# A change to a kernel

A Trainium2 kernel in raw Bass. Each change is traced through the code before it is run; then its result is given, and at the end why.

## The inputs

From the reference program:

~~~python
D_MODEL = 1024
BATCH = 1
SEQ = 512
DEPTH = 1
CHUNK = 64
Q_BLOCK = 128
TOKEN_BLOCK = 128
EPS = 1e-6
SB_HEADS = 8
SB_HEAD_DIM = 64
SB_WIDTH = SB_HEADS * SB_HEAD_DIM
MLA_HEADS = 8
MLA_NOPE_DIM = 64
MLA_ROPE_DIM = 32
MLA_QK_DIM = MLA_NOPE_DIM + MLA_ROPE_DIM
MLA_V_DIM = 64
MLA_Q_RANK = 384
MLA_KV_RANK = 256
MLA_WIDTH = MLA_HEADS * MLA_V_DIM
ROPE_THETA = 10000.0
MIX_WIDTH = SB_WIDTH + MLA_WIDTH
IN_SPLITS = (SB_WIDTH, 2 * SB_WIDTH, 3 * SB_WIDTH,
             3 * SB_WIDTH + MLA_Q_RANK,
             3 * SB_WIDTH + MLA_Q_RANK + MLA_KV_RANK)
IN_PROJ_WIDTH = 3 * SB_WIDTH + MLA_Q_RANK + MLA_KV_RANK + MLA_ROPE_DIM
PEER_HEADS = 8
PEER_N_KEYS = 128
PEER_N_EXPERTS = PEER_N_KEYS * PEER_N_KEYS
PEER_KEY_DIM = 256
PEER_HALF_DIM = PEER_KEY_DIM // 2
PEER_TOPK = 16
HEAD_DIM = 64
N_HEADS = D_MODEL // HEAD_DIM
ML_HEADS = N_HEADS // 4
FOX_HEADS = (N_HEADS - ML_HEADS) // 2
MOBA_HEADS = N_HEADS - ML_HEADS - FOX_HEADS
FOX_W = FOX_HEADS * HEAD_DIM
def setup_inputs(seed=0):
    out = dict(first_inputs(seed))
    for name, value in second_inputs(seed + 1).items():
        if name != "x":
            out[name + "_2"] = value
    return out
def setup_inputs(seed=0):
    import zlib
    import numpy as np
    out = dict(_drawn_inputs(seed))
    spreads = {}
    factors = {'attn_norm': 2.718,
     'cq_norm': 5.819,
     'ckv_norm': 3.772,
     'q_norm': 5.11,
     'k_norm': 5.144,
     'sb_out_norm': 5.322,
     'mla_out_norm': 5.332,
     'ffn_norm': 8.0,
     'peer_w_q': 5.248,
     'peer_sub_keys': 5.24,
     'peer_u': 5.77,
     'peer_v': 5.215,
     'b_ada_2': 7.261,
     'norm1_g_2': 8.0,
     'norm2_g_2': 22.819,
     'fox_f_bias_2': 25.389,
     'fox_q_g_2': 23.049,
     'fox_k_g_2': 25.532,
     'ml_conv_b_2': 64.0,
     'ml_i_bias_2': 64.0,
     'ml_f_bias_2': 43.493,
     'ml_h_g_2': 64.0,
     'moba_q_g_2': 24.601,
     'moba_k_g_2': 22.799,
     'ml_conv_w_2': 6.075}
    for name, (base, spread) in spreads.items():
        noise = np.random.default_rng([zlib.crc32(name.encode()), seed]).standard_normal(out[name].shape)
        drawn = base * np.exp(spread * noise) if base else spread * noise
        out[name] = __import__('jax').numpy.asarray(drawn.astype(out[name].dtype))
    for name, factor in factors.items():
        out[name] = (out[name] * factor).astype(out[name].dtype)
    return out
~~~

## The kernel

This version passes the check below. Parts that the changes do not touch are left out, as marked.

~~~python
from contextlib import ExitStack
import math
import numpy as np
import concourse.bass as bass
import concourse.mybir as mybir
F32 = mybir.dt.float32
F32R = mybir.dt.float32r
BF16 = mybir.dt.bfloat16
I32 = mybir.dt.int32
U32 = mybir.dt.uint32
ALU = mybir.AluOpType
ACT = mybir.ActivationFunctionType
AX = mybir.AxisListType.X
ds = bass.ds
P = 128
T = 512
TB = T // P
D = 1024
KD = D // P
EPS = 1e-6
MASKED = -1e30
SB_H, HD = 8, 64
SB_W = SB_H * HD
MLA_H, NOPE, ROPE, MLA_QK, MLA_V = 8, 64, 32, 96, 64
# ... lines 25 to 28 left out
PH, PK, PN, PD = 8, 16, 128, 128
# ... lines 30 to 43 left out
def program(nc, a, out):
    with ExitStack() as ctx:
# ... lines 46 to 50 left out
        def sem(name):
            return ctx.enter_context(nc.semaphore(name))
        psum = [ctx.enter_context(nc.psum_tensor(f"bank{i}", [P, 512], F32)) for i in range(2)]
        h_ps = ctx.enter_context(nc.psum_tensor("h_ps", [P, D], F32))
# ... lines 55 to 57 left out
        rows, rows_r = sb_twin("rows", [P, TB, D])
        hT, hT_r = sb_twin("hT", [P, KD, T])
        ident = sb("ident", [P, P])
# ... lines 61 to 76 left out
        stat = sb("stat", [P, 2, TB])
        rstd = sb("rstd", [P, 2, TB])
        ARENA = 38000
        arena_at = nc.sbuf_base
        arena = sb("arena", [P, ARENA])
# ... lines 82 to 94 left out
        at, place = 0, {}
# ... lines 96 to 102 left out
        def col(name, k):
            return vec[:, place[name][0] + k:place[name][0] + k + 1]
# ... lines 105 to 118 left out
        def counts_from_zero(sems):
            with nc.Block() as block:
                @block.gpsimd
                def _(pool):
                    for s in sems:
                        pool.sem_clear(s)
        norm_sems = [sem("norm_" + n) for n in ("squared", "mean_ready", "rstd_ready", "normed", "turned", "evacuated")]
        def norm_T(tag, src, segments, dst, dstT, gain_cols=None, shift_cols=None, gain_row=None,
                   ready=None, loads=None, scratch=None, pool_part=None, parts=None,
                   pe_first=None, dve_first=None, tbs=range(TB)):
# ... lines 129 to 136 left out
                    def _(sync):
                        loads(sync)
                if pool_part:
                    @block.gpsimd
                    def _(pool):
                        pool_part(pool)
# ... lines 143 to 211 left out
        attention_sems = [sem("att_" + n) for n in ("staged", "q_turned", "k_turned", "q_ready", "k_ready", "scores", "half",
                                           "ready_for_exp", "probs_ready", "probs_turned", "turned_out", "summed", "stored")]
        def attention(tag, kind, heads, K, scratch, stage, q_gain, k_gain, v, dst, mask, kbias=None,
                      decay=None, qk_T=None, loads=None):
# ... lines 216 to 239 left out
                    def _(sync):
                        loads(sync)
# ... lines 242 to 281 left out
                    def turn_probs(h, tb):
                        pe.wait_ge(probs_ready, TB * h + tb + 1 + AHEAD)
                        pe.wait_ge(turned_out, TB * h + tb + 1 + deep)
                        for j in range(tb + 1):
                            ins = nc.tensor.transpose(t_ps[tb % 2][:, j * P:(j + 1) * P],
                                                      probs[:, tb % 2, j * P:(j + 1) * P], ident[:, :])
                        ins.then_inc(turned, 1)
# ... lines 289 to 529 left out
        R = 6
        GT = 2 * P
        U_RING, V_RING, DIAG, Q_T, SC = 0, R * D, 2 * R * D, 2 * R * D + R * P, 2 * R * D + R * P + 2 * GT
        W_Q = SC + 2 * PH * 2 * PN
        KEYS_T = W_Q + KD * 2 * PD
        TK = KEYS_T + 2 * PH * PN
        PROJ_SB = TK + 1740
        Q_UP = PROJ_SB + TB * 3 * SB_W
# ... lines 538 to 549 left out
        ffn_gain = sb("ffn_gain", [P, D])
# ... lines 551 to 564 left out
        vec_loaded, vec_zeroed = sem("vec_loaded"), sem("vec_zeroed")
        pos_loaded, pos_float, pos_turned, gain_loaded = sem("pos_loaded"), sem("pos_float"), sem("pos_turned"), sem("gain_loaded")
        const_ready, vec_turned, vec_ready = sem("const_ready"), sem("vec_turned"), sem("vec_ready")
# ... lines 568 to 676 left out
            def _(act):
                act.wait_ge(angles, 2)
                nc.scalar.activation(sin[:, :, :].rearrange("p b j -> p (b j)"), ang[:, 3, :], ACT.Sin)
                nc.scalar.activation(cos[:, :, :].rearrange("p b j -> p (b j)"), ang[:, 4, :], ACT.Sin)
                act.wait_ge(vec_ready, 1)
                c0, n = place["c_2"]
                nc.scalar.activation(silu_c[:, :], vec[:, c0:c0 + n], ACT.Silu)
# ... lines 684 to 752 left out
            def _(act):
                for i, (c0, n) in enumerate(in_tiles):
                    for tb in range(TB):
                        act.wait_ge(in_summed, TB * i + tb + 1)
                        dst = proj_sb[:, tb, c0:c0 + n] if i < 4 else proj_lat[:, tb, c0 - CQ0:c0 - CQ0 + n]
                        nc.scalar.copy(dst, psum[(TB * i + tb) % 7][:, 0:n]).then_inc(in_copied, 1)
# ... lines 759 to 771 left out
        hT_flat = hT[:, :, :].rearrange("p k t -> p (k t)")
# ... lines 773 to 795 left out
            def _(sync):
                sync.dma_start(key_rows, a["peer_sub_keys"][0].rearrange("c h n d -> n (c h) d")).then_inc(keys_loaded, 16)
                for t in range(ADA_EARLY + 2, ADA_TILES):
                    load_ada(sync, t)
            @block.vector
            def _(dve):
                for t in range(ADA_EARLY, ADA_TILES):
                    ada_weigh(dve, t)
# ... lines 804 to 839 left out
            def _(pe):
                pe.wait_ge(keys_loaded, 16)
                for g in range(4):
                    for i in range(4):
                        ins = nc.tensor.transpose(psum[g][:, i * PN:(i + 1) * PN], key_rows[:, 4 * g + i, :], ident[:, :])
                    ins.then_inc(keys_turned, 1)
                for t in range(ADA_EARLY, ADA_TILES):
                    ada_turn(pe, t)
# ... lines 848 to 916 left out
        def after(engine, count, n):
            if n > 0:
# ... lines 919 to 925 stand in the diff
        def att_places(group, gap, offsets, sb_kT, mla_kT, sb_qT, mla_qT, s_ps, t_ps, o_ps, k_ps, q_ps, scratch, shared):
# ... lines 927 to 938 left out
        def due(p, slot, stage):
            at = slot - p.offsets[stage]
            u = at // p.gap
            return u + p.group * UNITS if at % p.gap == 0 and 0 <= u < UNITS else None
        def head_due(p, slot, lead):
            at = slot + lead
            n = at // (2 * p.gap)
            return n + p.group * UNITS // 2 if at % (2 * p.gap) == 0 and 0 <= n < UNITS // 2 else None
# ... lines 947 to 950 left out
        def turn_q(p, pe, head):
            kind, h, _, _, _ = head_bufs(p, head)
            K = MLA_QK if kind else HD
# ... lines 954 to 961 left out
        def turn_k(p, pe, head):
            kind, h, _, _, _ = head_bufs(p, head)
            K = MLA_QK if kind else HD
# ... lines 965 to 971 left out
        def copy_q(p, act, head):
            kind, h, n, qT, _ = head_bufs(p, head)
            K = MLA_QK if kind else HD
            act.wait_ge(pads_zeroed, p.group + 1)
            act.wait_ge(q_turned, head + 1)
            after(act, scored, 2 * (head - n) + 2)
            nc.scalar.activation(qT[0:K, :], p.q_ps[0:K, 0:GT], ACT.Copy,
                                 scale=gains[0:K, 0:1] if kind else float(HD) ** -0.5).then_inc(q_ready, 1)
        def copy_k(p, dve, head):
            kind, h, n, _, kT = head_bufs(p, head)
            K = MLA_QK if kind else HD
# ... lines 983 to 1049 left out
        def copy_probs(p, engine, copy, u):
            kind, h, tb, n = unit_of(p, u)
            engine.wait_ge(turned, u + 1)
            after(engine, summed, u)
            copy(p.probsT[:, 0:n], p.t_ps[:, 0:n]).then_inc(turned_out, 1)
# ... lines 1055 to 1064 left out
        def store_out(p, dve, u):
# ... lines 1066 to 1073 left out
            else:
                nc.vector.tensor_copy(rows[:, tb, h * HD:(h + 1) * HD], p.o_ps).then_inc(stored, 1)
        hT_of = [hT_flat[:, g * KD * GT:(g + 1) * KD * GT].rearrange("p (k t) -> p k t", t=GT) for g in range(2)]
        att_a = att_places(0, 2, (0, 1, 2, 3, 4, 5, 6, 7),
# ... lines 1078 to 1080 left out
        att_b = att_places(1, 4, (0, 1, 2, 3, 4, 5, 6, 7),
                           [view(Q_UP, 512)], [view(Q_UP + 512, 512)], [view(Q_UP + 1024, GT)], [view(Q_UP + 1280, GT)],
                           psum[4:5], psum[5], psum[7][:, GT:GT + HD], psum[5], psum[7], hT_flat[:, 2048:4096], True)
        w_o_all = a["w_o"][0].rearrange("(k p) n -> p k n", p=P)
# ... lines 1085 to 1143 stand in the diff
                @block.tensor
# ... lines 1145 to 1155 left out
                def _(dve):
# ... lines 1157 to 1162 left out
                    for tb in range(TB):
                        dve.wait_ge(summed, tb + 1)
                        for half in range(2):
# ... lines 1166 to 1176 stand in the diff
            for half in range(2):
# ... lines 1178 to 1194 stand in the diff
            nc.vector.tensor_tensor(mod[:, :], ada_ps[:, 0:n], vec[:, c0:c0 + n], ALU.add)
            dve.drain()
            for i, (norm, scale0) in enumerate((("norm1_g_2", SC1), ("norm2_g_2", SC2))):
# ... lines 1198 to 1206 stand in the diff
        sc = view(SC, 2, PH, 2 * PN)
# ... lines 1208 to 1211 left out
        best, best_exp, best_neg, best_sum = (view(TK + 1216, PK), view(TK + 1232, PK), view(TK + 1248, 1),
                                              view(TK + 1249, 1))
        pos, pos_f2, ids = view(TK + 1250, 2, PK), view(TK + 1282, 2, PK), view(TK + 1314, 2, PK)
        iota16 = view(TK + 1346, PK)
        iota16_i = view(TK + 1362, PK).bitcast(I32)
# ... lines 1217 to 1223 left out
        STEPS = PH * TB
        AHEAD = 1
        iota_ready = sem("iota_ready")
        best_ready, exp_done, chosen = sem("best_ready"), sem("exp_done"), sem("chosen")
        u_in = [sem(f"u_in{i}") for i in range(R)]
        v_in = [sem(f"v_in{i}") for i in range(R)]
        u_used, v_used, pre_ready, gelu_ready = sem("u_used"), sem("v_used"), sem("pre_ready"), sem("gelu_ready")
# ... lines 1231 to 1237 stand in the diff
        B0 = 4
        BE = B0 + att_b.gap * UNITS + 4
# ... lines 1240 to 1246 left out
        def pe_count(n):
# ... lines 1248 to 1281 stand in the diff
        X2, Y2 = PROJ_SB + 7680, PROJ_SB + 10800
# ... lines 1283 to 1292 left out
        late = hT_flat[:, 2048:4096]
# ... lines 1294 to 1696 left out
        def block2_pe(pe, slot):
# ... lines 1698 to 1710 left out
            if 0 <= t < 10 and k == 0:
# ... lines 1712 to 1714 left out
                if t == 0:
# ... lines 1716 to 1722 stand in the diff
                    after(pe, in2_half, t)
# ... lines 1724 to 1764 left out
        def block2_act(act, slot):
# ... lines 1766 to 1790 left out
            if 0 <= t < 10 and k == 0:
                act.wait_ge(in2_summed, t + 1)
                if t < 8:
                    nc.scalar.copy(proj2_dst(0, t)[:, 1, :], in2_bank(t, 1)[:, 0:TILES_2[t][1]]).then_inc(in2_copied, 1)
# ... lines 1795 to 1800 left out
                place_w_g(act, 0)
# ... lines 1802 to 1808 stand in the diff
            if slot == R0 + 4:
# ... lines 1810 to 1833 left out
        def block2_dve(dve, slot):
# ... lines 1835 to 1837 left out
            if slot in (4, 5):
                b = slot - 4
                dve.wait_ge(b_rstd, 3)
                nc.vector.tensor_scalar(rows[:, b, :], x[:, b, :], rstd[:, 0, b:b + 1], None, ALU.mult).then_inc(b_normed, 1)
# ... lines 1842 to 1846 left out
                rms_scale(dve, 0, 0)
# ... lines 1848 to 1858 stand in the diff
# ... lines 1859 to 1902 left out
# ... lines 1903 to 1912 stand in the diff
                    sync.dma_start(w_o_b[i], w_o_all[:, k0:k1, :]).then_inc(w_o_b_loaded, 16)
                for Q in range(PH + 1, 2 * PH):
                    load_w_q(sync, Q)
                    if Q == PH + 2:
                        sync.wait_ge(o1_added, 4)
# ... lines 1918 to 1927 left out
                sync.wait_ge(v_used, pe_count(STEPS * PK - R))
                for i in range(2):
# ... lines 1930 to 1936 stand in the diff
                        out=ring[:, n % R, :], out_offset=None, in_=a[table][0],
                        in_offset=bass.IndirectOffsetOnAxis(ap=expert[:, s % TB, j:j + 1], axis=0),
                    ).then_inc(arrived[n % R], 16)
# ... lines 1940 to 1947 stand in the diff
                                           allow_small_or_imprecise_dtypes=True).then_inc(places_ready, 1)
                        if i < STEPS:
                            if j == 0:
                                pool.wait_ge(chosen, i + 1)
                            after(pool, u_used, i * PK + j - R + 1)
# ... lines 1953 to 1958 stand in the diff
                                else:
                                    pool.wait_ge(v_used, pe_count(last + 1))
                            gather("peer_v", v_ring, v_in, i - 1, j)
            @block.tensor
            def _(pe):
# ... lines 1964 to 1999 left out
# ... lines 2000 to 2006 stand in the diff
                                                  ident[:, :])
                    ins.then_inc(b_turned, 1)
                def turn_h(k):
                    if k == 0:
                        pe.wait_ge(b_normed, 6)
                        pe.wait_ge(o1_added, 4)
                    after(pe, b_copied, KD + k - 3)
                    for i, tb in enumerate(B_TBS):
# ... lines 2015 to 2040 stand in the diff
                    after(act, coef_ready, s)
                    nc.scalar.activation(gelu, pre[:, s % 2, :], ACT.Gelu).then_inc(gelu_ready, 1)
                    act.preload_act_table_set("natural_log_exp_and_others")
                def spread(s, j):
# ... lines 2045 to 2049 left out
                    nc.scalar.activation(diag[:, m % R, :], ident[:, :], ACT.Copy,
                                         scale=coef[:, s % 2, j:j + 1]).then_inc(diag_ready, 1)
                def in_background(slot):
# ... lines 2053 to 2077 left out
                    if slot in (N4_0, N4_0 + 1):
                        tb = 2 + slot - N4_0
                        act.wait_ge(o1_added, tb + 1)
                        nc.scalar.activation(rows[:, tb, :], x[:, tb, :], ACT.Square,
                                             accum_out=stat[:, 0, tb:tb + 1]).then_inc(b_squared, 1)
                    if slot == N4_0 + 2:
# ... lines 2084 to 2086 left out
                        nc.scalar.activation(rstd[:, 0, 2:4], stat[:, 0, 2:4], ACT.Exp, scale=-0.5).then_inc(b_rstd, 1)
                    if N4_0 + 5 <= slot < N4_0 + 5 + KD // 2:
# ... lines 2089 to 2125 stand in the diff
                            act.wait_ge(y_added, 3)
                            nc.scalar.activation(rows[:, 2, :], x[:, 2, :], ACT.Square, accum_out=stat[:, 0, 2:3]).then_inc(b_squared, 1)
                        if i * PK + j == N5_0 + 2:
                            act.wait_ge(b_mean, 5)
# ... lines 2130 to 2138 stand in the diff
                    nc.vector.max_index(at[:, 0:8], top[:, 0:8], values_in)
# ... lines 2140 to 2143 left out
                    nc.vector.max_index(at[:, 8:16], top[:, 8:16], rest)
                    dve.drain()
# ... lines 2146 to 2152 stand in the diff
                    nc.vector.tensor_tensor(cand, half_top[:, 0, :].unsqueeze(2).to_broadcast([P, PK, PK]),
# ... lines 2154 to 2157 left out
                    nc.vector.tensor_scalar(best_neg, best[:, 0:1], -1.0, None, ALU.mult).then_inc(best_ready, 1)
# ... lines 2159 to 2210 left out
                def in_background(slot):
# ... lines 2212 to 2236 left out
                    if slot in (N4_0 + 3, N4_0 + 4):
                        tb = 2 + slot - N4_0 - 3
# ... lines 2239 to 2250 stand in the diff
                        if i < STEPS:
# ... lines 2252 to 2257 left out
                            add_value(i - 1, j)
# ... lines 2259 to 2271 stand in the diff
                        if i * PK + j == N5_0 + 1:
# ... lines 2273 to 2299 left out
            def _(sync):
                for i in range(2, S0):
                    load_b(sync, i)
                for h in range(KT_SLOTS):
                    move_row(sync, h)
            @block.gpsimd
            def _(pool):
                nc.gpsimd.memset(gate_of[1].bias, 0.0)
                nc.gpsimd.memset(conv_q_of[1], 0.0).then_inc(conv_padded, 1)
                pool.drain()
                nc.gpsimd.iota(gate_of[1].bias[0:SM_H, :], [[1, T]], base=0, channel_multiplier=0,
                               allow_small_or_imprecise_dtypes=True).then_inc(places_ready, 1)
# ... lines 2312 to 2427 left out
            def _(sync):
                sync.dma_start(w_out_b[0][:, 0:3, :], w_out_all[:, 0:KFOX, :]).then_inc(w_out_loaded, 16)
                sync.dma_start(w_out_b[0][:, 3:6, :], w_out_all[:, KFOX + KML:KD, :]).then_inc(w_out_loaded, 16)
                sync.dma_start(w_out_b[1], w_out_all[:, KFOX:KFOX + KML, :]).then_inc(w_out_loaded, 16)
                sync.dma_start(ml_gain_b, a["ml_h_g_2"].to_broadcast([P, ML_W])).then_inc(ml_gain_loaded, 16)
                for h in range(KT_SLOTS, SM_H):
                    move_row(sync, h)
            @block.gpsimd
            def _(pool):
                nc.gpsimd.memset(qT_b[HD:HD + 1, :, :], 1.0).then_inc(ones_ready, 1)
# ... lines 2438 to 2452 left out
            def _(act):
                for slot in B_SLOTS:
                    if (u := due2(att2_b, slot, 3)) is not None:
                        exponents2(att2_b, act, u)
                    if (u := due2(att2_b, slot, 1)) is not None:
                        exp_decay2(att2_b, act, u)
                    if (h := head2_due(att2_b, slot, 2)) is not None:
                        copy_q2(att2_b, act, h)
# ... lines 2461 to 2520 left out
            def _(sync):
                for odd in range(2):
                    load_gu(sync, 0, odd)
# ... lines 2524 to 2563 left out
        FIRST, LAST = range(2), range(2 + LOOP * DN_SLOTS, KF)
# ... lines 2565 to 2731 left out
~~~

## The check

Each version is built for the chip and then run in the instruction-level simulator with its race detector on. The run must end, and the outputs must be finite and agree with the reference within bounds. A version can fail by a data race, a semaphore race, a deadlock, NaN or inf, wrong values, a read of memory that it has not written, or a refusal by the build. The simulator fills memory that was never written with NaN and refuses most reads of bytes that still belong to an earlier tile.

## Change 1, to the kernel above

~~~diff
--- before.py
+++ after.py
@@ -919,7 +919,8 @@
                 engine.wait_ge(count, n)
         (pads_zeroed, q_turned, k_turned, q_ready, k_ready, scored, logged, ready_for_exp, probs_ready, turned, turned_out,
          summed, stored) = attention_sems
-        counts_from_zero(attention_sems)
+        opening_sems = [vec_zeroed, const_ready, pos_float, pos_turned, vec_turned, vec_ready]
+        counts_from_zero(attention_sems + norm_sems + opening_sems)
         UNITS = 4 * SB_H
         class Att:
             pass
@@ -1085,59 +1086,53 @@
         w_o_a = [view(SC, 4, D), view(0, 4, D)]
         w_o_loaded = sem("w_o_loaded")
         A_SLOTS = range(-3, 2 * UNITS + 8)
-        with nc.Block() as block:
-            @block.sync
-            def _(sync):
-                for i in range(2):
-                    sync.dma_start(w_o_a[i], w_o_all[:, 4 * i:4 * i + 4, :]).then_inc(w_o_loaded, 16)
-            @block.gpsimd
-            def _(pool):
-                nc.gpsimd.memset(view(W_Q, 2048)[HD:, :], 0.0).then_inc(pads_zeroed, 1)
-            @block.tensor
-            def _(pe):
-                for slot in A_SLOTS:
-                    if (u := due(att_a, slot, 6)) is not None:
-                        sum_values(att_a, pe, u)
-                    if (u := due(att_a, slot, 4)) is not None:
-                        turn_probs(att_a, pe, u)
-                    if (u := due(att_a, slot, 0)) is not None:
-                        score(att_a, pe, u)
-                    if (head := head_due(att_a, slot, 3)) is not None:
-                        turn_q(att_a, pe, head)
-                        turn_k(att_a, pe, head)
-            @block.scalar
-            def _(act):
-                act.preload_act_table_set("natural_log_exp_and_others")
-                for slot in A_SLOTS:
-                    if (u := due(att_a, slot, 3)) is not None:
-                        exponents(att_a, act, u)
-                    if (u := due(att_a, slot, 1)) is not None:
-                        log_one_plus(att_a, act, u)
-                    if (head := head_due(att_a, slot, 2)) is not None:
-                        copy_q(att_a, act, head)
-            @block.vector
-            def _(dve):
-                for slot in A_SLOTS:
-                    if (u := due(att_a, slot, 7)) is not None:
-                        store_out(att_a, dve, u)
-                    if (u := due(att_a, slot, 5)) is not None:
-                        copy_probs(att_a, dve, nc.vector.tensor_copy, u)
-                    if (u := due(att_a, slot, 2)) is not None:
-                        before_exp(att_a, dve, u)
-                    if (head := head_due(att_a, slot, 2)) is not None:
-                        copy_k(att_a, dve, head)
-        A_TBS = range(0, 2)
-        w_q = view(W_Q, KD, 2 * PD)
+        def att_a_pe(pe):
+            for slot in A_SLOTS:
+                if (u := due(att_a, slot, 6)) is not None:
+                    sum_values(att_a, pe, u)
+                if (u := due(att_a, slot, 4)) is not None:
+                    turn_probs(att_a, pe, u)
+                if (u := due(att_a, slot, 0)) is not None:
+                    score(att_a, pe, u)
+                if (head := head_due(att_a, slot, 3)) is not None:
+                    turn_q(att_a, pe, head)
+                    turn_k(att_a, pe, head)
+        def att_a_act(act):
+            for slot in A_SLOTS:
+                if (u := due(att_a, slot, 3)) is not None:
+                    exponents(att_a, act, u)
+                if (u := due(att_a, slot, 1)) is not None:
+                    log_one_plus(att_a, act, u)
+                if (head := head_due(att_a, slot, 2)) is not None:
+                    copy_q(att_a, act, head)
+        def att_a_dve(dve):
+            for slot in A_SLOTS:
+                if (u := due(att_a, slot, 7)) is not None:
+                    store_out(att_a, dve, u)
+                if (u := due(att_a, slot, 5)) is not None:
+                    copy_probs(att_a, dve, nc.vector.tensor_copy, u)
+                if (u := due(att_a, slot, 2)) is not None:
+                    before_exp(att_a, dve, u)
+                if (head := head_due(att_a, slot, 2)) is not None:
+                    copy_k(att_a, dve, head)
+        EARLY = 3
+        w_q_of = [view(V_RING + Q * KD * 2 * PD, KD, 2 * PD) if Q < EARLY else view(W_Q, KD, 2 * PD) for Q in range(2 * PH)]
+        w_q_early = sem("w_q_early")
         w_q_loaded, q_summed, q_copied = sem("w_q_loaded"), sem("q_summed"), sem("q_copied")
         sc_summed, sc_copied = sem("sc_summed"), sem("sc_copied")
         w_q_all = a["peer_w_q"][0].rearrange("(k p) n -> p k n", p=P)
+        def query_at(Q, late=False):
+            return (3 if late else 0) if Q == 0 else Q + (Q >= EARLY)
         def load_w_q(sync, Q):
-            h = Q % PH
-            after(sync, q_summed, 2 * Q)
-            sync.dma_start(w_q, w_q_all[:, :, h * 2 * PD:(h + 1) * 2 * PD]).then_inc(w_q_loaded, 16)
-        norm_T("n3_", rows, [(0, SB_W), (SB_W, MLA_H * MLA_V)], rows, hT_of[0], gain_cols=lambda k: col("sb_out_norm", k),
-               loads=lambda sync: load_w_q(sync, 0), scratch=hT_flat[:, 2048:4096].rearrange("p (b d) -> p b d", d=D),
-               tbs=A_TBS)
+            src = w_q_all[:, :, Q % PH * 2 * PD:(Q % PH + 1) * 2 * PD]
+            if Q < EARLY:
+                sync.dma_start(w_q_of[Q], src).then_inc(w_q_early, 16)
+                return
+            if Q == EARLY:
+                sync.wait_ge(stored, UNITS)
+            else:
+                sync.wait_ge(q_summed, 2 * query_at(Q - 1) + 2)
+            sync.dma_start(w_q_of[Q], src).then_inc(w_q_loaded, 16)
         def out_projection(tag, w, w_parts, order, loaded, gate_row=None):
             split_w, summed = sem(tag + "split"), sem(tag + "summed")
             with nc.Block() as block:
@@ -1166,11 +1161,12 @@
                             c = slice(half * 512, (half + 1) * 512)
                             nc.vector.tensor_tensor(x[:, tb, c], x[:, tb, c], psum[4 * half + tb][:, :], ALU.add)
         o1_summed, o1_added = sem("o1_summed"), sem("o1_added")
-        def o1_step(pe, g, banks, tb, k, w):
+        def o1_step(pe, g, banks, tb, k, w, at=None):
+            at = k if at is None else at
             for half in range(2):
                 ins = nc.tensor.matmul(banks[half][:, :], hT_of[g][:, k, tb % 2 * P:(tb % 2 + 1) * P],
-                                       w[:, half * 512:(half + 1) * 512], start=(k == 0), stop=(k == KD - 1))
-            if k == KD - 1:
+                                       w[:, half * 512:(half + 1) * 512], start=(at == 0), stop=(at == KD - 1))
+            if at == KD - 1:
                 ins.then_inc(o1_summed, 1)
         def o1_add(dve, banks, tb):
             dve.wait_ge(o1_summed, tb + 1)
@@ -1178,17 +1174,6 @@
                 c = slice(half * 512, (half + 1) * 512)
                 ins = nc.vector.tensor_tensor(x[:, tb, c], x[:, tb, c], banks[half][:, :], ALU.add)
             ins.then_inc(o1_added, 1)
-        with nc.Block() as block:
-            @block.tensor
-            def _(pe):
-                pe.wait_ge(w_o_loaded, 32)
-                for tb in A_TBS:
-                    for k in range(KD):
-                        o1_step(pe, 0, psum[2 * tb:2 * tb + 2], tb, k, w_o_a[k // 4][:, k % 4, :])
-            @block.vector
-            def _(dve):
-                for tb in A_TBS:
-                    o1_add(dve, psum[2 * tb:2 * tb + 2], tb)
         def add_bias(dve):
             dve.wait_ge(ada_turned, ADA_TILES)
             c0, n = place["b_ada_2"]
@@ -1198,9 +1183,6 @@
                 c0, n = place[norm]
                 nc.vector.scalar_tensor_tensor(out=mod_gain[:, i * KD:(i + 1) * KD], in0=mod[:, scale0:scale0 + KD],
                                                scalar=1.0, in1=vec[:, c0:c0 + n], op0=ALU.add, op1=ALU.mult)
-        norm_T("n4_", x, [(0, D)], rows, hT_of[0], gain_row=ffn_gain, tbs=A_TBS,
-               dve_first=add_bias,
-               pool_part=lambda pool: nc.gpsimd.memset(view(Q_UP, 1536)[HD:, :], 0.0).then_inc(pads_zeroed, 1))
         u_ring, v_ring = view(U_RING, R, D), view(V_RING, R, D)
         diag = view(DIAG, R, P)
         q_T = view(Q_T, 2, GT)
@@ -1231,7 +1213,6 @@
         coef_ready, diag_ready, y_added = sem("coef_ready"), sem("diag_ready"), sem("y_added")
         v_taken, h_placed = sem("v_taken"), sem("h_placed")
         b_squared, b_mean, b_rstd, b_normed, b_turned, b_copied = norm_sems
-        counts_from_zero(norm_sems)
         w_o_b = [view(PROJ_SB, 6, D), view(K_FULL, 2, D)]
         w_o_b_loaded = sem("w_o_b_loaded")
         B_TBS = range(2, 4)
@@ -1248,34 +1229,52 @@
             return n - dve_count(n)
         qs_ps = psum[6]
         def query_due(i):
-            if i < PH - 3:
-                return [(i + 3, 1)]
-            return [(i - 11 + PH, 8 if i == 11 else 1)] if 0 <= i - 11 < PH else []
-        def query(pe, Q, c):
-            pe.wait_ge(w_q_loaded, 16 * Q + 16)
-            after(pe, sc_copied, Q)
+            if i == 0:
+                return [(query_at(2), 1), (query_at(0, True), 8)]
+            if i < PH - 2:
+                return [(query_at(i + 2), 1)]
+            return [(query_at(i - 11 + PH), 8 if i == 11 else 1)] if 0 <= i - 11 < PH else []
+        def query_of(n):
+            if n in (query_at(0), query_at(0, True)):
+                return 0, slice(0, P) if n == 0 else slice(P, GT)
+            return (n if n < EARLY else n - 1), slice(0, GT)
+        def query(pe, n, c):
+            Q, t = query_of(n)
+            if Q < EARLY:
+                pe.wait_ge(w_q_early, 16 * EARLY)
+                pe.wait_ge(open_copied, KD + (2 if n == 0 else 4))
+            else:
+                pe.wait_ge(w_q_loaded, 16 * (Q - EARLY) + 16)
+            after(pe, sc_copied, n)
             if Q == PH and c == 0:
                 pe.wait_ge(b_copied, 2 * KD)
             for k in range(KD):
-                ins = nc.tensor.matmul(qs_ps[:, c * GT:(c + 1) * GT], w_q[:, k, c * PD:(c + 1) * PD],
-                                       hT_of[Q // PH][:, k, :], start=(k == 0), stop=(k == KD - 1))
+                ins = nc.tensor.matmul(qs_ps[:, c * GT + t.start:c * GT + t.stop], w_q_of[Q][:, k, c * PD:(c + 1) * PD],
+                                       hT_of[Q // PH][:, k, t], start=(k == 0), stop=(k == KD - 1))
             ins.then_inc(q_summed, 1)
-        def copy_query(act, Q):
-            act.wait_ge(q_summed, 2 * Q + 2)
-            after(act, sc_summed, Q)
-            nc.scalar.copy(q_T.rearrange("p c t -> p (c t)"), qs_ps[:, :]).then_inc(q_copied, 1)
-        def half_scores(pe, Q):
-            pe.wait_ge(q_copied, Q + 1)
-            for i in range(2):
+        def copy_query(act, n):
+            Q, t = query_of(n)
+            act.wait_ge(q_summed, 2 * n + 2)
+            after(act, sc_summed, n)
+            nc.scalar.copy(q_T[:, :, t], qs_ps[:, :].rearrange("p (c t) -> p c t", t=GT)[:, :, t]).then_inc(q_copied, 1)
+        def half_scores(pe, n):
+            Q, t = query_of(n)
+            pe.wait_ge(q_copied, n + 1)
+            for i in range(t.start // P, t.stop // P):
                 for c in range(2):
                     ins = nc.tensor.matmul(qs_ps[:, (2 * i + c) * PN:(2 * i + c + 1) * PN], q_T[:, c, i * P:(i + 1) * P],
                                            keysT[:, Q % PH + c * PH, :], start=True, stop=True)
             ins.then_inc(sc_summed, 1)
-        def copy_scores(act, Q):
-            act.wait_ge(sc_summed, Q + 1)
+        def copy_scores(act, n):
+            Q, t = query_of(n)
+            act.wait_ge(sc_summed, n + 1)
             if Q >= PH:
                 act.wait_ge(chosen, Q + 1)
-            nc.scalar.copy(sc[:, :, Q % PH, :], qs_ps[:, :].rearrange("p (i n) -> p i n", i=2)).then_inc(sc_copied, 1)
+            i = slice(t.start // P, t.stop // P)
+            nc.scalar.copy(sc[:, i, Q % PH, :],
+                           qs_ps[:, :].rearrange("p (i n) -> p i n", i=2)[:, i, :]).then_inc(sc_copied, 1)
+        def choice_slot(i):
+            return 5 if i == 0 else 0
         C0 = 17 * PK + 3
         SM_QK = 2 * SM_W
         NG = 36
@@ -1716,7 +1715,7 @@
                     pe.wait_ge(b_copied, 3 * KD)
                 after(pe, in2_copied, min(t - 1, 8) if t < 8 else 8)
                 if t == 9:
-                    pe.wait_ge(sc_copied, 2 * PH)
+                    pe.wait_ge(sc_copied, 2 * PH + 1)
             if 0 <= t < 8:
                 n, b = TILES_2[t][1], k // 4
                 if k == 4:
@@ -1802,7 +1801,7 @@
             if slot == I0 + 6 * KD + 2:
                 place_w_g(act, 6)
             if slot == R0:
-                act.wait_ge(q_summed, 4 * PH)
+                act.wait_ge(q_summed, 4 * PH + 2)
                 rms_square(act, 0, 0)
             if slot == R0 + 2:
                 rms_square(act, 0, 1)
@@ -1848,11 +1847,11 @@
             if slot == R0 + 6:
                 rms_scale(dve, 0, 1)
             if slot == I0 + 6:
-                dve.wait_ge(sc_summed, 2 * PH)
+                dve.wait_ge(sc_summed, 2 * PH + 1)
                 nc.vector.memset(w_g_a, 0.0).then_inc(gates_zeroed, 1)
             if slot == I0 + 7 * KD:
-                dve.wait_ge(sc_copied, 2 * PH)
-                dve.wait_ge(sc_summed, 2 * PH)
+                dve.wait_ge(sc_copied, 2 * PH + 1)
+                dve.wait_ge(sc_summed, 2 * PH + 1)
                 nc.vector.memset(conv_q_of[0], 0.0).then_inc(conv_padded, 1)
                 nc.vector.memset(conv_in_of[0][:, :, 0:CONV - 1], 0.0).then_inc(gates_zeroed, 1)
             if slot == G0:
@@ -1903,10 +1902,131 @@
         def count_b(i):
             return loaded_by[i % 2] + 16 * (i // 2 + 1)
         assert C0 + O2_0 + 2 * KD + 4 <= (STEPS + 1) * PK
+        def share_exp(act, s):
+            act.wait_ge(best_ready, s + 1)
+            nc.scalar.activation(best_exp, best, ACT.Exp, bias=best_neg, accum_out=best_sum).then_inc(exp_done, 1)
+        def place_h(act, tb):
+            after(act, u_used, tb * PH * PK)
+            if tb >= 2:
+                act.wait_ge(b_normed, tb + 4)
+            for half in range(2):
+                c = slice(half * 512, (half + 1) * 512)
+                ins = nc.scalar.copy(h_ps[:, c], rows[:, tb, c])
+            ins.then_inc(h_placed, 1)
+        open_squared, open_mean, open_rstd, open_normed, open_turned, open_copied = opening_sems
+        n3_junk = hT_flat[:, 2048:4096].rearrange("p (b d) -> p b d", d=D)
+        HALVES = (slice(0, 512), slice(512, D))
+        def turn_block(pe, tb):
+            pe.wait_ge(open_normed, 4 + tb + 1)
+            for q in range(2):
+                for j in range(4):
+                    k = 4 * q + j
+                    ins = nc.tensor.transpose(psum[4 + q][:, j * P:(j + 1) * P], rows[:, tb, k * P:(k + 1) * P], ident[:, :])
+                ins.then_inc(open_turned, 1)
+        def copy_block(act, tb):
+            for q in range(2):
+                act.wait_ge(open_turned, KD + 2 * tb + q + 1)
+                nc.scalar.copy(hT_of[0][:, 4 * q:4 * q + 4, tb * P:(tb + 1) * P],
+                               psum[4 + q][:, :].rearrange("p (k t) -> p k t", t=P)).then_inc(open_copied, 1)
+        def opening_pe(pe):
+            for k in range(KD + 3):
+                if k < KD:
+                    if k % 4 == 0:
+                        pe.wait_ge(open_normed, 2 * (k // 4) + 2)
+                    after(pe, open_copied, k - 2)
+                    for i in range(2):
+                        ins = nc.tensor.transpose(psum[4 + k % 3][:, i * P:(i + 1) * P], rows[:, i, k * P:(k + 1) * P],
+                                                  ident[:, :])
+                    ins.then_inc(open_turned, 1)
+                if k == 3:
+                    pe.wait_ge(w_o_loaded, 32)
+                if k >= 3:
+                    pe.wait_ge(open_copied, k - 2)
+                    o1_step(pe, 0, psum[2:4], 0, k - 3, w_o_a[(k - 3) // 4][:, (k - 3) % 4, :])
+            for at, k in enumerate((0, 4, 5, 6, 7, 1, 2, 3)):
+                if at == 3:
+                    turn_block(pe, 0)
+                if at == 5:
+                    for c in range(2):
+                        query(pe, 0, c)
+                    half_scores(pe, 0)
+                o1_step(pe, 0, psum[0:2], 1, k, w_o_a[k // 4][:, k % 4, :], at)
+            turn_block(pe, 1)
+            for c in range(2):
+                query(pe, 1, c)
+            half_scores(pe, 1)
+        def opening_act(act):
+            act.wait_ge(stored, UNITS)
+            for s, c in enumerate(HALVES):
+                nc.scalar.activation(n3_junk[:, 1, c], rows[:, 1, c], ACT.Square,
+                                     accum_out=stat[:, s, 1:2]).then_inc(open_squared, 1)
+            act.wait_ge(open_mean, 2)
+            nc.scalar.activation(stat[:, :, 0:2], stat[:, :, 0:2], ACT.Ln)
+            act.drain()
+            nc.scalar.activation(rstd[:, :, 0:2], stat[:, :, 0:2], ACT.Exp, scale=-0.5).then_inc(open_rstd, 1)
+            for k in range(KD):
+                act.wait_ge(open_turned, k + 1)
+                nc.scalar.activation(hT_of[0][:, k, :], psum[4 + k % 3][:, 0:GT], ACT.Copy,
+                                     scale=col("sb_out_norm", k)).then_inc(open_copied, 1)
+            def root(tb):
+                act.wait_ge(open_mean, 2 + tb + 1)
+                nc.scalar.activation(stat[:, 0, tb:tb + 1], stat[:, 0, tb:tb + 1], ACT.Ln)
+                act.drain()
+                nc.scalar.activation(rstd[:, 0, tb:tb + 1], stat[:, 0, tb:tb + 1], ACT.Exp, scale=-0.5).then_inc(open_rstd, 1)
+            root(0)
+            copy_block(act, 0)
+            act.wait_ge(o1_added, 1)
+            place_h(act, 0)
+            copy_query(act, 0)
+            copy_scores(act, 0)
+            share_exp(act, 0)
+            act.wait_ge(o1_added, 2)
+            nc.scalar.activation(rows[:, 1, :], x[:, 1, :], ACT.Square, accum_out=stat[:, 0, 1:2]).then_inc(open_squared, 1)
+            root(1)
+            copy_block(act, 1)
+            copy_query(act, 1)
+            copy_scores(act, 1)
+        def opening_dve(dve, choose):
+            dve.drain()
+            for s, c in enumerate(HALVES):
+                nc.vector.scalar_tensor_tensor(out=n3_junk[:, 0, c], in0=rows[:, 0, c], scalar=1.0, in1=rows[:, 0, c],
+                                               op0=ALU.mult, op1=ALU.mult, accum_out=stat[:, s, 0:1])
+            dve.drain()
+            dve.wait_ge(open_squared, 2)
+            for s in range(2):
+                nc.vector.tensor_scalar(stat[:, s, 0:2], stat[:, s, 0:2], 1.0 / SB_W, EPS, ALU.mult,
+                                        ALU.add).then_inc(open_mean, 1)
+            dve.wait_ge(open_rstd, 1)
+            for s, c in enumerate(HALVES):
+                for tb in range(2):
+                    nc.vector.tensor_scalar(rows[:, tb, c], rows[:, tb, c], rstd[:, s, tb:tb + 1], None,
+                                            ALU.mult).then_inc(open_normed, 1)
+            add_bias(dve)
+            def mean(tb):
+                nc.vector.tensor_scalar(stat[:, 0, tb:tb + 1], stat[:, 0, tb:tb + 1], 1.0 / D, EPS, ALU.mult,
+                                        ALU.add).then_inc(open_mean, 1)
+            def scale(tb):
+                dve.wait_ge(open_rstd, 1 + tb + 1)
+                nc.vector.scalar_tensor_tensor(out=rows[:, tb, :], in0=x[:, tb, :], scalar=rstd[:, 0, tb:tb + 1],
+                                               in1=ffn_gain[:, :], op0=ALU.mult, op1=ALU.mult).then_inc(open_normed, 1)
+            o1_add(dve, psum[2:4], 0)
+            dve.drain()
+            nc.vector.scalar_tensor_tensor(out=rows[:, 0, :], in0=x[:, 0, :], scalar=1.0, in1=x[:, 0, :], op0=ALU.mult,
+                                           op1=ALU.mult, accum_out=stat[:, 0, 0:1])
+            dve.drain()
+            mean(0)
+            scale(0)
+            choose(0)
+            o1_add(dve, psum[0:2], 1)
+            dve.wait_ge(open_squared, 2 + 1)
+            mean(1)
+            scale(1)
         with nc.Block() as block:
             @block.sync
             def _(sync):
-                for Q in range(1, PH + 1):
+                for i in range(2):
+                    sync.dma_start(w_o_a[i], w_o_all[:, 4 * i:4 * i + 4, :]).then_inc(w_o_loaded, 16)
+                for Q in range(PH + 1):
                     load_w_q(sync, Q)
                 sync.wait_ge(stored, 2 * UNITS)
                 for i, (k0, k1) in enumerate(((0, 6), (6, 8))):
@@ -1930,7 +2050,13 @@
                     load_b(sync, i)
             @block.gpsimd
             def _(pool):
+                nc.gpsimd.memset(view(W_Q, 2048)[HD:, :], 0.0).then_inc(pads_zeroed, 1)
+                pool.drain()
                 nc.gpsimd.iota(iota16_i, [[1, PK]], base=0, channel_multiplier=0).then_inc(iota_ready, 1)
+                pool.drain()
+                pool.wait_ge(q_turned, UNITS // 2)
+                nc.gpsimd.memset(view(Q_UP, 1536)[HD:, :], 0.0).then_inc(pads_zeroed, 1)
+                pool.drain()
                 def gather(table, ring, arrived, s, j):
                     n = s * PK + j
                     nc.gpsimd.indirect_dma_start(
@@ -1940,8 +2066,8 @@
                 for i in range(STEPS + 1):
                     for j in range(PK):
                         if i == 2 * PH + 5 and j == 0:
-                            pool.wait_ge(q_copied, 2 * PH)
-                            pool.wait_ge(sc_summed, 2 * PH)
+                            pool.wait_ge(q_copied, 2 * PH + 1)
+                            pool.wait_ge(sc_summed, 2 * PH + 1)
                             nc.gpsimd.memset(gate_of[0].bias, 0.0)
                             pool.drain()
                             nc.gpsimd.iota(gate_of[0].bias[0:SM_H, :], [[1, GT]], base=0, channel_multiplier=0,
@@ -1953,6 +2079,8 @@
                             gather("peer_u", u_ring, u_in, i, j)
                         if i >= 1:
                             last = (i - 1) * PK + j - R
+                            if last == -R:
+                                pool.wait_ge(q_summed, 2 * query_at(0, True) + 2)
                             if last >= 0:
                                 if on_dve(last):
                                     pool.wait_ge(v_taken, dve_count(last + 1))
@@ -2000,7 +2128,7 @@
                 def turn_mixed(k):
                     if k == 0:
                         pe.wait_ge(b_normed, 4)
-                        pe.wait_ge(sc_copied, PH)
+                        pe.wait_ge(sc_copied, PH + 1)
                     after(pe, b_copied, k - 3)
                     for i, tb in enumerate(B_TBS):
                         ins = nc.tensor.transpose(psum[4 + k % 4][:, i * P:(i + 1) * P], rows[:, tb, k * P:(k + 1) * P],
@@ -2015,26 +2143,21 @@
                         ins = nc.tensor.transpose(psum[4 + k % 4][:, i * P:(i + 1) * P], rows[:, tb, k * P:(k + 1) * P],
                                                   ident[:, :])
                     ins.then_inc(b_turned, 1)
-                for Q in range(3):
-                    for c in range(2):
-                        query(pe, Q, c)
-                    half_scores(pe, Q)
+                att_a_pe(pe)
+                opening_pe(pe)
                 for i in range(STEPS + 1):
                     for j in range(PK):
                         in_background(i * PK + j - B0)
                         block2_pe(pe, i * PK + j - C0)
                         if i >= 1 and j not in DVE_J:
                             values(i - 1, j)
-                        for Q, j0 in query_due(i):
+                        for n, j0 in query_due(i):
                             if j in (j0, j0 + 3):
-                                query(pe, Q, (j - j0) // 3)
+                                query(pe, n, (j - j0) // 3)
                             if j == j0 + 5:
-                                half_scores(pe, Q)
+                                half_scores(pe, n)
             @block.scalar
             def _(act):
-                def share_exp(s):
-                    act.wait_ge(best_ready, s + 1)
-                    nc.scalar.activation(best_exp, best, ACT.Exp, bias=best_neg, accum_out=best_sum).then_inc(exp_done, 1)
                 def gelus(s):
                     act.preload_act_table_set("gelu_and_others")
                     act.wait_ge(pre_ready, s + 1)
@@ -2089,37 +2212,25 @@
                         for k in range(2 * (slot - N4_0 - 5), 2 * (slot - N4_0 - 5) + 2):
                             act.wait_ge(b_turned, KD + k + 1)
                             nc.scalar.copy(hT_of[1][:, k, :], psum[4 + k % 4][:, 0:GT]).then_inc(b_copied, 1)
-                def place_h(tb):
-                    after(act, u_used, tb * PH * PK)
-                    if tb >= 2:
-                        act.wait_ge(b_normed, tb + 4)
-                    for half in range(2):
-                        c = slice(half * 512, (half + 1) * 512)
-                        ins = nc.scalar.copy(h_ps[:, c], rows[:, tb, c])
-                    ins.then_inc(h_placed, 1)
                 act.preload_act_table_set("natural_log_exp_and_others")
-                place_h(0)
-                for Q in range(3):
-                    copy_query(act, Q)
-                    copy_scores(act, Q)
-                    if Q < AHEAD:
-                        share_exp(Q)
+                att_a_act(act)
+                opening_act(act)
                 for i in range(STEPS + 1):
                     for j in range(PK):
                         if i % PH == 0 and j == 0 and 1 <= i // PH < TB:
-                            place_h(i // PH)
+                            place_h(act, i // PH)
                         if i >= 1:
                             if j == 0:
                                 gelus(i - 1)
                             if j not in DVE_J:
                                 spread(i - 1, j)
-                        if i + AHEAD < STEPS and j == 5:
-                            share_exp(i + AHEAD)
-                        for Q, j0 in query_due(i):
+                        if i + AHEAD < STEPS and j == choice_slot(i) + 5:
+                            share_exp(act, i + AHEAD)
+                        for n, j0 in query_due(i):
                             if j == j0 + 4:
-                                copy_query(act, Q)
+                                copy_query(act, n)
                             if j == j0 + 6:
-                                copy_scores(act, Q)
+                                copy_scores(act, n)
                         in_background(i * PK + j - B0)
                         block2_act(act, i * PK + j - C0)
                         if i * PK + j == N5_0:
@@ -2130,9 +2241,6 @@
                             n5_act(act, 2)
             @block.vector
             def _(dve):
-                dve.wait_ge(iota_ready, 1)
-                nc.vector.tensor_copy(iota16, iota16_i)
-                dve.drain()
                 def top16(values_in, rest, top, at):
                     nc.vector.max(top[:, 0:8], values_in)
                     dve.drain()
@@ -2146,7 +2254,7 @@
                 def choose_half(s, c):
                     tb, h = s // PH, s % PH
                     if c == 0:
-                        dve.wait_ge(sc_copied, tb // 2 * PH + h + 1)
+                        dve.wait_ge(sc_copied, query_at(tb // 2 * PH + h, tb == 1) + 1)
                     top16(sc[:, tb % 2, h, c * PN:(c + 1) * PN], left, half_top[:, c, :], half_at_u[:, c, :])
                 def choose_pairs(s):
                     nc.vector.tensor_copy(half_at, half_at_u)
@@ -2239,12 +2347,16 @@
                         dve.wait_ge(b_rstd, 2)
                         nc.vector.scalar_tensor_tensor(out=rows[:, tb, :], in0=x[:, tb, :], scalar=rstd[:, 0, tb:tb + 1],
                                                        in1=ffn_gain[:, :], op0=ALU.mult, op1=ALU.mult).then_inc(b_normed, 1)
-                for s in range(AHEAD):
+                def choose(s):
                     for c in range(2):
                         choose_half(s, c)
                     choose_pairs(s)
                     choose_places(s)
                     choose_experts(s)
+                dve.wait_ge(iota_ready, 1)
+                nc.vector.tensor_copy(iota16, iota16_i)
+                att_a_dve(dve)
+                opening_dve(dve, choose)
                 for i in range(STEPS + 1):
                     s = i + AHEAD
                     for j in range(PK):
@@ -2259,13 +2371,14 @@
                         if i >= PH + 1 and i % PH == 1 and j == 0:
                             add(i // PH - 1)
                         if s < STEPS:
-                            if j in (0, 2):
-                                choose_half(s, j // 2)
-                            if j == 4:
+                            m = j - choice_slot(i)
+                            if m in (0, 2):
+                                choose_half(s, m // 2)
+                            if m == 4:
                                 choose_pairs(s)
-                            if j == 6:
+                            if m == 6:
                                 choose_places(s)
-                            if j == 8:
+                            if m == 8:
                                 choose_experts(s)
                         in_background(i * PK + j - B0)
                         block2_dve(dve, i * PK + j - C0)
~~~

### Trace

1. Hunks in order.
- Semaphores: `opening_sems` (six old ones) and `norm_sems` are cleared with `attention_sems`.
- Attention A becomes `att_a_pe/act/dve`. `w_q_of` puts Q 0..2 in V_RING. `query_at` and the `load_w_q` waits are new. The n3 norm goes.
- `o1_step` gains `at`. The A out-projection block, the n4 norm and the later clear go.
- `query`, `half_scores` and the copies take an index n; head 0 is split into n=0 (tb 0) and n=3 (tb 1).
- Totals go from 2*PH to 2*PH+1.
- `opening_pe/act/dve` are new, on banks 0..6, `ada_ps`, `x`, `rows`, `stat`, `rstd`, `hT` and the buffers of the query and choice steps.
- The pool gains two memsets and a `q_summed` wait. Choice slots shift at i=0.

2. Arena layout. U_RING 0..6144, V_RING 6144..12288, DIAG to 13056, Q_T to 13568, SC 13568..17664, W_Q to 19712, KEYS_T to 21760. Three early weights of 8*256=2048 fill V_RING exactly. `w_o_a` sits at SC..17664 and 0..4096, so there is no overlap with them. The operands of `att_a` (1078-1080) are left out; whether A touches V_RING or the iota's TK bytes cannot be read here.

3. Who overwrites early weights? The v gather at i=1, j=0 has `last == -R` and waits `q_summed` ≥ 2*3+2 = 8. The n=0..3 queries give two each, so 8 means Q0, Q1, Q2 and late Q0 are all read. PE issues n=3 at i=0, j=8 and 11, before any `values`, so the wait is reachable and closes the reuse.

4. Query numbering by hand. Opening: 0, 1. i=0: n=2 (j 1, 4, 6) and n=3 (j 8, 11, 13). i=1: `query_at(3)`=4. i=5: 8. i=11: `query_at(8)`=9. i=18: 16. That is 17 in rising order, so `sc_copied` ends at 17 and `q_summed` at 34, matching 2*PH+1 and 4*PH+2. Loads: Q=3 waits `stored` 32 (A's qT/kT in W_Q are finished). Q=4 waits 2*4+2=10, after n=4. Q=8 waits 18, after n=8. `w_q_loaded` for Q=3 is 16.

5. Split shapes. n=0: columns 0:128 and 256:384 of bank 6, then scores at 0:256, copied to `sc[:, 0:1, 0, :]`. n=3: 128:256 and 384:512, scores at 256:512, to `sc[:, 1:2, 0, :]`. Both sides are [P,2,128] and [P,1,256]. Each group starts and stops before the next, so clearing has-written bits loses no partial sum.

6. Could `copy_scores(0)` destroy `w_o_a[0]` while tb 1 is still multiplying? It writes SC..SC+256, inside row k=0. The order (0,4,5,6,7,1,2,3) reads k=0 at at=0, before `half_scores(0)` at at=5; rows 1..3 start at SC+1024. Row k=2 (SC+2048) is touched only by n≥1, after all steps. U_RING 0..4096 holds k 4..7, read at at=1..4; the first u gather waits `chosen` 1, which descends from `half_scores(0)`. The Trainium skill, on TensorE, says matmuls start and complete in program order, so that semaphore covers the earlier reads.

7. hT. `copy_block(0)` writes tokens 0:128 of `hT_of[0]`; tb 1's steps read 128:256. tb 0's steps precede `turn_block(0)` in PE order. `copy_block(1)` follows `turn_block(1)`, issued after all steps. n=0 waits `open_copied` 10, n=1 waits 12; the total is 8+2+2.

8. Banks 4..6. Transpose k uses 4+k%3 and waits `open_copied` k-2, the previous user's copy. At k=10 PE has waited for 8, so `turn_block(0)` and query bank 6 are free. Before `turn_block(1)`, query 0's wait for 10 freed banks 4, 5. Does bank sharing collide elsewhere? The skill's PSUM page makes any two engines in one bank and quadrant at once an error. `place_h(0)` waits `o1_added` 1, so if `h_ps` is `psum[2:4]`, DVE has finished reading it. `psum[0:2]` is read by `o1_add(.., 1)`; ACT waits `o1_added` 2 before any `diag` spread, which `values` needs. `ada_ps` is defined on left-out lines; the input projection's `% 7` spares bank 7, and att_b's PE writes to 7 come after `open_normed`, past `add_bias`.

9. Stat chain. ACT: `open_squared` 2; DVE drains its accumulators, waits 2, `open_mean` 2; ACT Ln, drain, Exp, `open_rstd` 1; four `open_normed`. PE waits 2 at k=0 (columns 0:512, both tb) and 4 at k=4. tb 0: `o1_add`, drain, square over `rows[:, 0]` (PE's transposes precede `o1_summed`), drain, mean 3, rstd 2, normed 5. tb 1: ACT square after `o1_added` 2, squared 3, mean 4, rstd 3, normed 6. Each count meets its wait, with one incrementing engine per semaphore.

10. Does the opening cycle? PE at at=3 needs normed 5: that needs `o1_summed` 1 (issued) and ACT `root(0)` after its eight copies. PE at at=5 needs `q_copied` 1: ACT goes `copy_block(0)`, `place_h`, `copy_query`. ACT `share_exp(0)` needs `best_ready` 1, from `choose(0)`, which needs `sc_copied` 1, already done by ACT. DVE then needs `o1_summed` 2, and PE has passed `half_scores(0)`. No cycle appears.

11. First loop trip. choose(1) at j=5, 7 needs `sc_copied` 2, given by the opening. `choose_pairs` is at j=9, `share_exp(1)` at 10, places at 11. i=1 needs 3 (n=2, copied at i=0, j=7); i=2 needs 5 (n=4). s=8 asks `query_at(0, True)`+1=4, s=16 asks 10. Group 1's copy waits `chosen` Q+1, past both tokens of head h. `turn_mixed` uses bank 6 after 9 copies, that is n 0..8.

12. Removed blocks and their implied barriers. A to opening: ACT waits `stored` 32, DVE runs in order and drains, PE waits `open_normed`, which descends from both; the junk in `hT_flat[:, 2048:]` is thus after A, and before att_b's use through `open_squared` and `open_mean`. The Q_UP memset waits `q_turned` 16, all A heads, and `copy_q` for B waits `pads_zeroed` 2. The dropped drain after the `iota16` copy is replaced by the one opening `opening_dve`. `place_h(0)` reads normalised rows: `open_turned` follows `open_normed` 5.

13. Weighing. No printed wait comes up short and no count disagrees. The riskiest new access is `copy_scores(0)` into SC under a live `w_o_a[0]`; the order tuple with k=0 first closes it. Residual doubt is A's unseen operands against V_RING and TK. The forecast is a pass.

Verdict before the run: it passes the check (chance of passing: 77 in 100).

### Result

The version passed the check. It also gave the right result on a Trainium2 chip.

## Why change 1 passed

A near version failed with a data race:

~~~text
RaceCondition: Single-core race (core 0)
WRITE(arena) without proper synchronization with prior op READ(arena) which is PE instruction #1028, but this WRITE is only synchronized with PE instructions through #1027. The current op is SDMA packets on SWDGE queue 0 (qPoolDynamic) engines 0,1,2,3,4,5,6,7,8,9,10,11,12,13,14,15 (#0 on engine 0).
Prior Instruction I-6502 :  PE Matmult out=[dt.float32@bank0_set:[[512, 128], [1, 512]]] in=[dt.float32@arena_set:[[38000, 128], [1, 512]], dt.float32@hT_set+1152:[[4096, 128], [1, 128]]] start_tensor_calc=False stop_tensor_calc=False tile_size=(128, 128) tile_position=(0, 0) 
[cut]
~~~

From that version to this one:

~~~diff
--- before.py
+++ after.py
@@ -1162,9 +1162,10 @@
                             nc.vector.tensor_tensor(x[:, tb, c], x[:, tb, c], psum[4 * half + tb][:, :], ALU.add)
         o1_summed, o1_added = sem("o1_summed"), sem("o1_added")
-        def o1_step(pe, g, banks, tb, k, w):
+        def o1_step(pe, g, banks, tb, k, w, at=None):
+            at = k if at is None else at
             for half in range(2):
                 ins = nc.tensor.matmul(banks[half][:, :], hT_of[g][:, k, tb % 2 * P:(tb % 2 + 1) * P],
-                                       w[:, half * 512:(half + 1) * 512], start=(k == 0), stop=(k == KD - 1))
-            if k == KD - 1:
+                                       w[:, half * 512:(half + 1) * 512], start=(at == 0), stop=(at == KD - 1))
+            if at == KD - 1:
                 ins.then_inc(o1_summed, 1)
         def o1_add(dve, banks, tb):
@@ -1943,12 +1944,12 @@
                     pe.wait_ge(open_copied, k - 2)
                     o1_step(pe, 0, psum[2:4], 0, k - 3, w_o_a[(k - 3) // 4][:, (k - 3) % 4, :])
-            for k in range(KD):
-                if k == 3:
+            for at, k in enumerate((0, 4, 5, 6, 7, 1, 2, 3)):
+                if at == 3:
                     turn_block(pe, 0)
-                if k == 4:
+                if at == 5:
                     for c in range(2):
                         query(pe, 0, c)
                     half_scores(pe, 0)
-                o1_step(pe, 0, psum[0:2], 1, k, w_o_a[k // 4][:, k % 4, :])
+                o1_step(pe, 0, psum[0:2], 1, k, w_o_a[k // 4][:, k % 4, :], at)
             turn_block(pe, 1)
             for c in range(2):
~~~

The easiest place to break was U_RING, arena 0..6144. `w_o_a[1]`, `view(0, 4, D)`, holds rows k=4..7 in 0..4096, and the peer_u gathers write the same bytes. Their first guard is `pool.wait_ge(chosen, i + 1)`. Value 1 descends from `choose(0)`, which waits for scores from `half_scores(0)`, so it covers only PE work issued up to the end of that call.

The near version ran k in order with `half_scores(0)` at k == 4, leaving rows 4..7 of token block 1 to be read afterwards. The message shows this: hT offset 1152 = 4*256+128 is k=4 of block 1, its other input starts at arena 0, and the output is bank0. The SWDGE write is ordered only through #1027, likely the last matmul of `half_scores(0)`. The message prints no address for the write; it is likely a peer_u gather, since the v ring starts at 6144.

The tuple `(0, 4, 5, 6, 7, 1, 2, 3)` reads rows 4..7 at at=1..4, before `half_scores(0)` at at=5. By the Trainium skill's TensorE page, matmuls complete in program order, so the same wait now covers them. Row 0 stays first because `copy_scores(0)` writes SC..SC+256; rows 1..3 start at SC+1024. `start=(at == 0)` and `stop=(at == KD - 1)` keep the reordered sum one accumulation group.

The trace in hindsight. Step 6 decided it: k 4..7 are read at at=1..4, and the first u gather's `chosen` 1 descends from `half_scores(0)` at at=5. Step 13 named `copy_scores(0)` into SC as the riskiest access; the near run broke on the other half of step 6, the gather into U_RING. Step 2 left A's unseen operands against V_RING and TK open; step 8 rested on a guess that `h_ps` is `psum[2:4]` and on the unseen `ada_ps`. The simulator pass shows no race from these in that run, and the chip run gave right values.

To carry over. When block barriers are removed and a DMA reuses weight bytes, find which matmul the DMA's semaphore descends from, and check that every matmul reading those bytes is issued before it on TensorE.
